# A change to a kernel

A Trainium2 kernel in Tile. Each change is traced through the code before it is run; then its result is given, and at the end why.

## The inputs

From the reference program:

~~~python
D_MODEL = 1024
BATCH = 1
SEQ = 1024
DEPTH = 2
MIX_WIDTH = D_MODEL
A_HEADS = 4
A_HEAD_DIM = MIX_WIDTH // 2 // A_HEADS
A_WIDTH = A_HEADS * A_HEAD_DIM
B_HEADS = 4
B_HEAD_DIM = MIX_WIDTH // 2 // B_HEADS
B_WIDTH = B_HEADS * B_HEAD_DIM
IN_AB = A_WIDTH + 2 * B_WIDTH
CONV_WIDTH = 31
POOL_WINDOWS = (2, 4, 8, 16)
C_GROUPS = len(POOL_WINDOWS)
C_GROUP_DIM = D_MODEL // C_GROUPS
D_FF = int(math.ceil((8 * D_MODEL / 3) / 256) * 256)
N_EVEN = (DEPTH + 1) // 2
N_ODD = DEPTH // 2
RMS_EPS = 1e-6
LN_EPS = 1e-5
kernel_name = "hybrid_fnet_conformer_poolformer_encoder"
_drawn_inputs = setup_inputs
def setup_inputs(seed: int = 0) -> dict:
    key = jax.random.key(seed)
    ks = jax.random.split(key, 20)
    f32 = jnp.float32
    nrm = lambda k, shape, fan_in: jax.random.normal(k, shape, f32) * (fan_in ** -0.5)
    gain = lambda k, shape: 1.0 + 0.05 * jax.random.normal(k, shape, f32)
    return {
        "x": jax.random.normal(ks[0], (BATCH, SEQ, D_MODEL), f32),
        "norm_mix_g": gain(ks[1], (DEPTH, D_MODEL)),
        "norm_ffn_g": gain(ks[2], (DEPTH, D_MODEL)),
        "w_in_ab": nrm(ks[3], (N_EVEN, D_MODEL, IN_AB), D_MODEL),
        "fnet_map": nrm(ks[4], (N_EVEN, A_HEADS, A_HEAD_DIM, A_HEAD_DIM), A_HEAD_DIM),
        "conv_w": nrm(ks[5], (N_EVEN, CONV_WIDTH, B_WIDTH), CONV_WIDTH),
        "conv_b": 0.02 * jax.random.normal(ks[6], (N_EVEN, B_WIDTH), f32),
        "conv_ln_g": gain(ks[7], (N_EVEN, B_WIDTH)),
        "conv_ln_b": 0.02 * jax.random.normal(ks[8], (N_EVEN, B_WIDTH), f32),
        "w_out_ab": nrm(ks[9], (N_EVEN, MIX_WIDTH, D_MODEL), MIX_WIDTH),
        "pool_map": nrm(ks[10], (N_ODD, C_GROUPS, C_GROUP_DIM, C_GROUP_DIM), C_GROUP_DIM),
        "pool_scale": 1.0 + 0.1 * jax.random.normal(ks[11], (N_ODD, D_MODEL), f32),
        "ffn_w_gate": nrm(ks[12], (DEPTH, D_MODEL, D_FF), D_MODEL),
        "ffn_w_up": nrm(ks[13], (DEPTH, D_MODEL, D_FF), D_MODEL),
        "ffn_w_down": nrm(ks[14], (DEPTH, D_FF, D_MODEL), D_FF),
        "final_g": gain(ks[15], (D_MODEL,)),
    }
def setup_inputs(seed=0):
    import zlib
    import numpy as np
    out = dict(_drawn_inputs(seed))
    spreads = {}
    factors = {'conv_b': 3.744, 'conv_ln_b': 7.314}
    for name, (base, spread) in spreads.items():
        noise = np.random.default_rng([zlib.crc32(name.encode()), seed]).standard_normal(out[name].shape)
        drawn = base * np.exp(spread * noise) if base else spread * noise
        out[name] = __import__('jax').numpy.asarray(drawn.astype(out[name].dtype))
    for name, factor in factors.items():
        out[name] = (out[name] * factor).astype(out[name].dtype)
    return out
~~~

## The kernel

This version passes the check below.

~~~python
import math
from contextlib import ExitStack
import numpy as np
import concourse.bass as bass
import concourse.tile as tile
from concourse import mybir
from concourse._compat import with_exitstack
F32 = mybir.dt.float32
F32R = mybir.dt.float32r
AF = mybir.ActivationFunctionType
ALU = mybir.AluOpType
PSUM = bass.MemoryType.PSUM
P = 128
S = 1024
D = 1024
KD = D // P
FF = 2816
NF = FF // P
TH = 512
TAPS = 31
PAD = TAPS // 2
UW = S + 2 * PAD
GROUPS = [4, 4, 4, 4, 4, 2]
WINDOWS = (2, 4, 8, 16)
RMS_EPS = 1e-6
LN_EPS = 1e-5
HALVES = (slice(0, TH), slice(TH, S))
V_MIX, V_FFN, V_FIN, V_CB, V_LG, V_LB, V_PS = 0, 16, 32, 40, 44, 48, 52
NV = 60
@with_exitstack
def trunk(ctx: ExitStack, tc: tile.TileContext, xT, vecs, cw, w_in, w_out, fmap, pmap,
          wg, wu, wd, cen_m, dft_h, dft_l, seq_h, seq_l, out):
    nc = tc.nc
    const = ctx.enter_context(tc.tile_pool(name="const", bufs=1))
    psum = ctx.enter_context(tc.tile_pool(name="psum", bufs=1, space=PSUM))
    arena = ctx.enter_context(tc.tile_pool(name="arena", bufs=1))
    def big(name, dt=F32, shape=(P, 1024)):
        return arena.tile(list(shape), dt, tag="big", name=name, bufs=30)
    def wide(name, cols=UW, dt=F32):
        return arena.tile([P, cols], dt, tag="wide", name=name, bufs=4)
    def half(name, dt=F32):
        return arena.tile([P, TH], dt, tag="half", name=name, bufs=8)
    def small(name, dt=F32):
        return arena.tile([P, TH], dt, tag="ln", name=name, bufs=4)
    def bank(tag="ps"):
        return psum.tile([P, TH], F32, tag=tag, name=tag, bufs=4 if tag == "ps" else 2)
    TT = nc.vector.tensor_tensor
    STT = nc.vector.scalar_tensor_tensor
    vec = const.tile([P, NV], F32, name="vec")
    nc.gpsimd.dma_start(vec, vecs)
    cwt = const.tile([P, 4, TAPS], F32, name="cwt")
    nc.gpsimd.dma_start(cwt, cw)
    ones = const.tile([P, P], F32, name="ones")
    nc.vector.memset(ones, 1.0 / P)
    onesd = const.tile([P, P], F32, name="onesd")
    nc.vector.memset(onesd, 1.0 / D)
    cen = const.tile([P, P], F32, name="cen")
    nc.gpsimd.dma_start(cen, cen_m)
    eps = const.tile([P, 2], F32, name="eps")
    nc.vector.memset(eps[:, 0:1], RMS_EPS)
    nc.vector.memset(eps[:, 1:2], LN_EPS)
    gneg = const.tile([P, NV], F32, name="gneg")
    nc.vector.tensor_scalar(out=gneg, in0=vec, scalar1=-0.5, scalar2=None, op0=ALU.mult)
    def split(hi, lo, src, eng=None):
        nc.scalar.copy(hi, src)
        (eng or nc.vector).tensor_tensor(out=lo, in0=src, in1=hi.bitcast(F32), op=ALU.subtract)
    def mm3(ps, lhs, rhs, start, stop):
        (lh, ll), (rh, rl) = lhs, rhs
        nc.tensor.matmul(ps, lh, rh, start=start, stop=False)
        nc.tensor.matmul(ps, lh, rl, start=False, stop=False)
        nc.tensor.matmul(ps, ll, rh, start=False, stop=stop)
    def load_w(src, cols=1024, eng=None, q=nc.sync):
        raw = arena.tile([P, 1024], F32, tag="raw", name="raw", bufs=2)
        q.dma_start(raw[:, :cols], src)
        wh = arena.tile([P, 1024], F32R, tag="w", name="wh", bufs=6)
        wl = arena.tile([P, 1024], F32R, tag="w", name="wl", bufs=6)
        split(wh[:, :cols], wl[:, :cols], raw[:, :cols], eng)
        return wh, wl
    def wslice(w, i):
        return w[0][:, i * P:(i + 1) * P], w[1][:, i * P:(i + 1) * P]
    def rsqrt2(ps, e, alloc):
        y, v = alloc("y"), alloc("v")
        nc.scalar.activation(y, ps, AF.Abs_reciprocal_sqrt, bias=eps[:, e:e + 1])
        STT(out=v, in0=ps, scalar=(RMS_EPS, LN_EPS)[e], in1=y, op0=ALU.add, op1=ALU.mult)
        TT(out=v, in0=v, in1=y, op=ALU.mult)
        STT(out=v, in0=v, scalar=-3.0, in1=y, op0=ALU.add, op1=ALU.mult)
        return v
    def sq_acc(acc, src, first):
        if first:
            nc.scalar.activation(acc, src, AF.Square)
        else:
            sq = half("sq")
            nc.scalar.activation(sq, src, AF.Square)
            TT(out=acc, in0=acc, in1=sq, op=ALU.add)
    def inv_from(acc):
        ps = bank("lnp")
        nc.tensor.matmul(ps, onesd, acc, start=True, stop=True)
        return rsqrt2(ps, 0, half)
    def inv_rms(xs, t):
        acc = half("acc")
        for k in range(KD):
            sq_acc(acc, xs[k][:, HALVES[t]], k == 0)
        return inv_from(acc)
    gx_h = [big(f"gxh{k}", F32R) for k in range(KD)]
    gx_l = [big(f"gxl{k}", F32R) for k in range(KD)]
    xin = [big(f"xin{k}") for k in range(KD)]
    def load_x(t, eng):
        for k in range(KD):
            eng.dma_start(xin[k][:, HALVES[t]], xT[k][:, HALVES[t]])
        return [xin[k][:, HALVES[t]] for k in range(KD)]
    def split_x(t, xin):
        hs = HALVES[t]
        for k in range(KD):
            g = gneg[:, V_MIX + k:V_MIX + k + 1]
            nc.scalar.activation(gx_h[k][:, hs], xin[k], AF.Copy, scale=g)
            STT(out=gx_l[k][:, hs], in0=xin[k], scalar=g, in1=gx_h[k][:, hs].bitcast(F32),
                op0=ALU.mult, op1=ALU.subtract)
    def acc_x(xin):
        acc = half("acc")
        for k in range(KD):
            sq_acc(acc, xin[k], k == 0)
        return acc
    def in_w(m, q=nc.sync):
        return load_w(w_in[m], q=q)
    def in_mm(w, t):
        ps = bank()
        for k in range(KD):
            mm3(ps, wslice(w, k), (gx_h[k][:, HALVES[t]], gx_l[k][:, HALVES[t]]), k == 0, k == KD - 1)
        return ps
    invs = [None, None]
    us = [wide(f"u{c}") for c in range(4)]
    for u in us:
        nc.gpsimd.memset(u[:, 0:PAD], 0.0)
        nc.gpsimd.memset(u[:, PAD + S:UW], 0.0)
    def vg(c, t, wv, wgt):
        vg_evac(c, t, in_mm(wv, t), in_mm(wgt, t))
    def vg_evac(c, t, pv, pg):
        vt, g = half("vt"), half("g")
        TT(out=vt, in0=pv, in1=invs[t], op=ALU.mult)
        TT(out=g, in0=pg, in1=invs[t], op=ALU.mult)
        nc.scalar.activation(g, g, AF.Sigmoid)
        TT(out=us[c][:, PAD + t * TH:PAD + (t + 1) * TH], in0=vt, in1=g, op=ALU.mult)
    xin0 = load_x(0, nc.sync)
    wv = in_w(4, nc.scalar)
    split_x(0, xin0)
    pv = [in_mm(wv, 0)]
    wgt = in_w(8, nc.scalar)
    xin1 = load_x(1, nc.sync)
    pg = [in_mm(wgt, 0)]
    acc = acc_x(xin0)
    split_x(1, xin1)
    invs[0] = inv_from(acc)
    pv.append(in_mm(wv, 1))
    acc = acc_x(xin1)
    pg.append(in_mm(wgt, 1))
    invs[1] = inv_from(acc)
    for t in range(2):
        vg_evac(0, t, pv[t], pg[t])
    for c in range(1, 4):
        w1 = in_w(4 + c), in_w(8 + c)
        for t in range(2):
            vg(c, t, *w1)
    df_hl = half("df_hl", F32R)
    df_h, df_l = df_hl[:, 0:2 * P], df_hl[:, 2 * P:4 * P]
    nc.gpsimd.dma_start(df_h, dft_h)
    nc.gpsimd.dma_start(df_l, dft_l)
    fm_h, fm_l = load_w(fmap, 512)
    tb_h = [big(f"tbh{i}", F32R, (P, 2, 4, P)) for i in range(2)]
    tb_l = [big(f"tbl{i}", F32R, (P, 2, 4, P)) for i in range(2)]
    for i in range(2):
        ps = bank()
        mm3(ps, (df_h[:, i * P:(i + 1) * P], df_l[:, i * P:(i + 1) * P]),
            (fm_h[:, :512], fm_l[:, :512]), True, True)
        psv = ps.rearrange("p (h e) -> p h e", h=4)
        for hh in range(2):
            pv = psv[:, 2 * hh:2 * hh + 2, :]
            nc.scalar.copy(tb_h[hh][:, :, i, :], pv)
            TT(out=tb_l[hh][:, :, i, :], in0=pv, in1=tb_h[hh][:, :, i, :].bitcast(F32), op=ALU.subtract)
    for dst in tb_h + tb_l:
        nc.vector.tensor_scalar(out=dst[:, :, 2:4, :], in0=dst[:, :, 0:2, :].bitcast(F32),
                                scalar1=-1.0, scalar2=None, op0=ALU.mult)
    sq_h, sq_l = [None] * 4, [None] * 4
    def load_seq(c):
        sq_h[c], sq_l[c] = big(f"sqh{c}", F32R), big(f"sql{c}", F32R)
        nc.gpsimd.dma_start(sq_h[c], seq_h[c])
        nc.gpsimd.dma_start(sq_l[c], seq_l[c])
    load_seq(0)
    load_seq(1)
    z_h, z_l = [], []
    for h in range(4):
        w = in_w(h)
        at = big("at")
        for t in range(2):
            TT(out=at[:, HALVES[t]], in0=in_mm(w, t), in1=invs[t], op=ALU.mult)
        zs = half("zs")
        z_h.append(big("zh", F32R))
        z_l.append(big("zl", F32R))
        q = [at[:, a * 256:(a + 1) * 256] for a in range(4)]
        z0, z1 = zs[:, 0:256], zs[:, 256:512]
        TT(out=z0, in0=q[0], in1=q[2], op=ALU.add)
        TT(out=z1, in0=q[1], in1=q[3], op=ALU.add)
        TT(out=q[0], in0=q[0], in1=q[2], op=ALU.subtract)
        TT(out=q[1], in0=q[1], in1=q[3], op=ALU.subtract)
        TT(out=q[2], in0=z0, in1=z1, op=ALU.add)
        TT(out=q[3], in0=z0, in1=z1, op=ALU.subtract)
        split(z_h[h], z_l[h], at)
    load_seq(2)
    load_seq(3)
    PLAN = ([(2, 1)], [(0, 1), (1, 2)], [(3, 1)], [(0, 1), (1, 0)])
    yb_h = [big(f"ybh{k}", F32R) for k in range(4)] + [None] * 4
    yb_l = [big(f"ybl{k}", F32R) for k in range(4)] + [None] * 4
    for cp in range(2):
        for h in range(4):
            yv_h = yb_h[h].rearrange("p (d c) -> p c d", c=4)
            yv_l = yb_l[h].rearrange("p (d c) -> p c d", c=4)
            wcs = []
            for c in (2 * cp, 2 * cp + 1):
                ps = bank()
                psv = ps.rearrange("p (j n) -> p j n", j=2)
                for j in range(2):
                    n = len(PLAN[c])
                    for i, (zi, tb) in enumerate(PLAN[c]):
                        o = zi * 256 + j * P
                        rhs = tuple(tt[h // 2][:, h % 2, tb:tb + 2, :].rearrange("p a e -> p (a e)")
                                    for tt in (tb_h, tb_l))
                        mm3(psv[:, j, :], (z_h[h][:, o:o + P], z_l[h][:, o:o + P]), rhs, i == 0, i == n - 1)
                wh, wl = half("wch", F32R), half("wcl", F32R)
                nc.scalar.copy(wh, ps)
                TT(out=wl, in0=ps, in1=wh.bitcast(F32), op=ALU.subtract)
                wcs.append((wh, wl))
            ps = bank()
            psv = ps.rearrange("p (c n) -> p c n", c=2)
            for ci, (wh, wl) in enumerate(wcs):
                c = 2 * cp + ci
                n = 0
                for j in range(2):
                    for r in range(2):
                        o = (j * 2 + r) * P
                        g = (r * 2 + j) * 256
                        mm3(psv[:, ci, :], (wh[:, o:o + P], wl[:, o:o + P]),
                            (sq_h[c][:, g:g + 256], sq_l[c][:, g:g + 256]), n == 0, n == 3)
                        n += 1
            nc.scalar.copy(yv_h[:, 2 * cp:2 * cp + 2, :], psv)
            TT(out=yv_l[:, 2 * cp:2 * cp + 2, :], in0=psv,
               in1=yv_h[:, 2 * cp:2 * cp + 2, :].bitcast(F32), op=ALU.subtract)
    xs = [big(f"x{k}") for k in range(KD)]
    for k in range(KD):
        nc.sync.dma_start(xs[k], xT[k])
    def op_one(hf, w, m, t):
        ks = range(4 * hf, 4 * hf + 4)
        ps = bank()
        for k in ks:
            mm3(ps, wslice(w, (k % 4) * 2 + m % 2),
                (yb_h[k][:, HALVES[t]], yb_l[k][:, HALVES[t]]), k == ks[0], k == ks[-1])
        TT(out=xs[m][:, HALVES[t]], in0=ps, in1=xs[m][:, HALVES[t]], op=ALU.add)
    for mp in range(4):
        w = load_w(w_out[mp])
        for m in (2 * mp, 2 * mp + 1):
            for t in range(2):
                op_one(0, w, m, t)
    def conv_dve(c):
        acc = psum.tile([P, S], F32, tag="acc", name="acc", bufs=1)
        cv = []
        for i in range(TAPS - 1):
            wv = cwt[:, c, i:i + 1]
            src = us[c][:, i:i + S]
            if i == 0:
                nc.vector.tensor_scalar(out=acc, in0=src, scalar1=wv,
                                        scalar2=vec[:, V_CB + c:V_CB + c + 1],
                                        op0=ALU.mult, op1=ALU.add)
            else:
                STT(out=acc, in0=src, scalar=wv, in1=acc, op0=ALU.mult, op1=ALU.add)
        for t in range(2):
            cv.append(arena.tile([P, TH], F32, tag="cv", name="cv", bufs=4))
            o = TAPS - 1 + t * TH
            STT(out=cv[t], in0=us[c][:, o:o + TH], scalar=cwt[:, c, TAPS - 1:TAPS],
                in1=acc[:, HALVES[t]], op0=ALU.mult, op1=ALU.add)
        return cv
    def conv_pool(c):
        cv = []
        for t in range(2):
            a = arena.tile([P, TH], F32, tag="cv", name="cv", bufs=4)
            cv.append(a)
            for i in range(TAPS):
                wv = cwt[:, c, i:i + 1]
                src = us[c][:, i + t * TH:i + (t + 1) * TH]
                if i == 0:
                    nc.gpsimd.tensor_scalar(out=a, in0=src, scalar1=wv,
                                            scalar2=vec[:, V_CB + c:V_CB + c + 1],
                                            op0=ALU.mult, op1=ALU.add)
                else:
                    pr = arena.tile([P, TH], F32, tag="pr", name="pr", bufs=2)
                    nc.gpsimd.tensor_scalar(out=pr, in0=src, scalar1=wv, scalar2=None, op0=ALU.mult)
                    nc.gpsimd.tensor_tensor(out=a, in0=a, in1=pr, op=ALU.add)
        return cv
    def conv_ln(c, cv):
        yb_h[4 + c], yb_l[4 + c] = big(f"ybh{4 + c}", F32R), big(f"ybl{4 + c}", F32R)
        for t in range(2):
            hs = HALVES[t]
            ps = bank("lnp")
            nc.tensor.matmul(ps, cen, cv[t], start=True, stop=True)
            sq = small("sq")
            nc.scalar.activation(sq, ps, AF.Square)
            ps2 = bank("lnp")
            nc.tensor.matmul(ps2, ones, sq, start=True, stop=True)
            rs = rsqrt2(ps2, 1, small)
            TT(out=rs, in0=ps, in1=rs, op=ALU.mult)
            sv = small("sv")
            nc.scalar.activation(sv, rs, AF.Silu, bias=vec[:, V_LB + c:V_LB + c + 1],
                                 scale=gneg[:, V_LG + c:V_LG + c + 1])
            split(yb_h[4 + c][:, hs], yb_l[4 + c][:, hs], sv)
    cvs = [conv_pool(0)] + [None] * 3
    for c in range(1, 4):
        cvs[c] = conv_dve(c)
        conv_ln(c, cvs[c])
        if c == 1:
            conv_ln(0, cvs[0])
    for t in range(2):
        for mp in range(4):
            w = load_w(w_out[4 + mp])
            for m in (2 * mp, 2 * mp + 1):
                op_one(1, w, m, t)
    def ffn(layer):
        h_h = [big(f"hh{k}", F32R) for k in range(KD)]
        h_l = [big(f"hl{k}", F32R) for k in range(KD)]
        gcol = V_FFN + 8 * layer
        for t in range(2):
            inv = inv_rms(xs, t)
            for k in range(KD):
                hf = half("hf")
                STT(out=hf, in0=xs[k][:, HALVES[t]], scalar=gneg[:, gcol + k:gcol + k + 1],
                    in1=inv, op0=ALU.mult, op1=ALU.mult)
                split(h_h[k][:, HALVES[t]], h_l[k][:, HALVES[t]], hf)
        acts = {}
        def gate_up(f):
            g_w = load_w(wg[layer, f])
            u_w = load_w(wu[layer, f])
            alloc = wide if f % 4 == 0 else big
            a_h, a_l = alloc("ah", dt=F32R), alloc("al", dt=F32R)
            acts[f] = (a_h, a_l)
            for t in range(2):
                hs = HALVES[t]
                pg, pu = bank(), bank()
                for ps, w in ((pg, g_w), (pu, u_w)):
                    for k in range(KD):
                        mm3(ps, wslice(w, k), (h_h[k][:, hs], h_l[k][:, hs]), k == 0, k == KD - 1)
                s = half("s")
                nc.scalar.activation(s, pg, AF.Silu)
                TT(out=s, in0=pu, in1=s, op=ALU.mult)
                split(a_h[:, hs], a_l[:, hs], s)
        offs = [sum(GROUPS[:i]) for i in range(len(GROUPS))]
        def down(gi):
            gk = GROUPS[gi]
            base = offs[gi] * P * D
            def wload(mp):
                n = P * gk * 256
                src = wd[layer, base + mp * n:base + (mp + 1) * n].rearrange("(p q) -> p q", p=P)
                return load_w(src, gk * 256)
            def one(w, m, t):
                hs = HALVES[t]
                ps = bank()
                for i in range(gk):
                    a_h, a_l = acts[offs[gi] + i]
                    mm3(ps, wslice(w, i * 2 + m % 2), (a_h[:, hs], a_l[:, hs]), i == 0, i == gk - 1)
                TT(out=xs[m][:, hs], in0=ps, in1=xs[m][:, hs], op=ALU.add)
            if gi == len(GROUPS) - 1:
                for t in range(2):
                    for mp in range(4):
                        w = wload(mp)
                        for m in (2 * mp, 2 * mp + 1):
                            one(w, m, t)
            else:
                for mp in range(4):
                    w = wload(mp)
                    for m in (2 * mp, 2 * mp + 1):
                        for t in range(2):
                            one(w, m, t)
        ends = {offs[i] + GROUPS[i] - 1: i for i in range(len(GROUPS))}
        for f in range(NF):
            gate_up(f)
            if f - 1 in ends:
                down(ends[f - 1])
        down(len(GROUPS) - 1)
    ffn(0)
    invs = [inv_rms(xs, t) for t in range(2)]
    M = 8
    HW = S + 2 * M
    for g, w in enumerate(WINDOWS):
        pw = load_w(pmap[g], 512)
        pairs = []
        for kk in range(2):
            k = 2 * g + kk
            hp = wide("hp", HW)
            nc.gpsimd.memset(hp[:, 0:M], 0.0)
            nc.gpsimd.memset(hp[:, M + S:HW], 0.0)
            for t in range(2):
                STT(out=hp[:, M + t * TH:M + (t + 1) * TH], in0=xs[k][:, HALVES[t]],
                    scalar=gneg[:, V_MIX + 8 + k:V_MIX + 8 + k + 1], in1=invs[t],
                    op0=ALU.mult, op1=ALU.mult)
            cur, width, step = hp, HW, 1
            while step < w:
                nxt = wide("pw", HW)
                width -= step
                TT(out=nxt[:, 0:width], in0=cur[:, 0:width], in1=cur[:, step:step + width], op=ALU.add)
                cur, step = nxt, 2 * step
            off = M - w // 2
            d = big("pd")
            hv = hp[:, M:M + S]
            STT(out=d, in0=cur[:, off:off + S], scalar=1.0 / w, in1=hv, op0=ALU.mult, op1=ALU.subtract)
            for pos in list(range(w // 2)) + list(range(S - w // 2 + 1, S)):
                cnt = min(pos + w // 2, S) - max(pos - w // 2, 0)
                STT(out=d[:, pos:pos + 1], in0=cur[:, off + pos:off + pos + 1], scalar=1.0 / cnt,
                    in1=hv[:, pos:pos + 1], op0=ALU.mult, op1=ALU.subtract)
            dh, dl = big("dh", F32R), big("dl", F32R)
            split(dh, dl, d)
            pairs.append((dh, dl))
        for mi in range(2):
            m = 2 * g + mi
            for t in range(2):
                hs = HALVES[t]
                ps = bank()
                for kk in range(2):
                    mm3(ps, wslice(pw, kk * 2 + mi), (pairs[kk][0][:, hs], pairs[kk][1][:, hs]),
                        kk == 0, kk == 1)
                STT(out=xs[m][:, hs], in0=ps, scalar=vec[:, V_PS + m:V_PS + m + 1], in1=xs[m][:, hs],
                    op0=ALU.mult, op1=ALU.add)
    ffn(1)
    for t in range(2):
        hs = HALVES[t]
        inv = inv_rms(xs, t)
        for k in range(KD):
            o = half("o")
            STT(out=o, in0=xs[k][:, hs], scalar=gneg[:, V_FIN + k:V_FIN + k + 1], in1=inv,
                op0=ALU.mult, op1=ALU.mult)
            nc.sync.dma_start(out[k][:, hs], o)
def _round_f32r(a):
    b = np.ascontiguousarray(a, np.float32).view(np.uint32).astype(np.uint64)
    b = (b + 0x7FF + ((b >> 12) & 1)) & 0xFFFFF000
    return b.astype(np.uint32).view(np.float32)
def _pair(a):
    hi = _round_f32r(a.astype(np.float32))
    return hi, (a.astype(np.float32) - hi).astype(np.float32)
def _tables():
    i = np.arange(P)
    ang = 2.0 * np.pi * np.outer(i, i) / P
    norm = 1.0 / math.sqrt(S * P)
    dft = np.concatenate([np.sin(ang), np.cos(ang)], 1)
    b = np.arange(256)
    d = np.arange(256)
    blocks = []
    for c in range(4):
        th = 2.0 * np.pi * ((np.outer(b, 4 * d + c)) % S) / S
        for fn in (np.cos, np.sin):
            m = fn(th) * norm
            for j in range(2):
                blocks.append(m[j * P:(j + 1) * P])
    seq = np.concatenate(blocks, 1).reshape(P, 4, 1024).transpose(1, 0, 2)
    return _pair(dft) + _pair(seq)
def _cols(v):
    return np.ascontiguousarray(v.reshape(-1, P).T)
def kernel(**inputs):
    import concourse.bacc as _bacc
    from concourse.bass_utils import run_bass_kernel_spmd as _run
    f = {k: np.ascontiguousarray(v) for k, v in inputs.items()}
    a = {}
    a["xT"] = np.ascontiguousarray(f["x"][0].T).reshape(KD, P, S)
    a["vecs"] = np.concatenate(
        [_cols(f["norm_mix_g"]), _cols(f["norm_ffn_g"]), _cols(f["final_g"]), _cols(f["conv_b"]),
         _cols(f["conv_ln_g"]), _cols(f["conv_ln_b"]), _cols(f["pool_scale"])], 1)
    a["cw"] = np.ascontiguousarray(f["conv_w"][0].reshape(TAPS, 4, P).transpose(2, 1, 0))
    def tiles(w, mw):
        k, m = w.shape
        return np.ascontiguousarray(
            w.reshape(k // P, P, m // mw, mw).transpose(2, 1, 0, 3)).reshape(m // mw, P, k // P * mw)
    a["w_in"] = tiles(f["w_in_ab"][0], P)
    wo = f["w_out_ab"][0]
    a["w_out"] = np.concatenate([tiles(wo[:512], 256), tiles(wo[512:], 256)], 0)
    a["fmap"] = np.ascontiguousarray(f["fnet_map"][0].transpose(1, 0, 2)).reshape(P, 512)
    a["pmap"] = np.stack([tiles(f["pool_map"][0, g], 256)[0] for g in range(4)])
    a["wg"] = np.stack([tiles(f["ffn_w_gate"][l], P) for l in range(2)])
    a["wu"] = np.stack([tiles(f["ffn_w_up"][l], P) for l in range(2)])
    wd = []
    for l in range(2):
        parts, o = [], 0
        for g in GROUPS:
            parts.append(tiles(f["ffn_w_down"][l, o * P:(o + g) * P], 256).reshape(-1))
            o += g
        wd.append(np.concatenate(parts))
    a["wd"] = np.stack(wd)
    a["cen"] = (np.eye(P) - 1.0 / P).astype(np.float32)
    a["dft_h"], a["dft_l"], a["seq_h"], a["seq_l"] = _tables()
    nc = _bacc.Bacc("TRN2", target_bir_lowering=False, num_devices=1)
    arrays, args = {}, []
    for name, v in a.items():
        v = np.ascontiguousarray(v)
        arrays[f"in_{name}"] = v
        args.append(nc.dram_tensor(f"in_{name}", v.shape, mybir.dt.from_np(v.dtype), kind="ExternalInput").ap())
    args.append(nc.dram_tensor("out_0", (KD, P, S), F32, kind="ExternalOutput").ap())
    with tile.TileContext(nc) as tc:
        trunk(tc, *args)
    r = _run(nc, [arrays], core_ids=[0])
    got = np.asarray(r.results[0]["out_0"]).reshape(D, S)
    return np.ascontiguousarray(got.T).reshape(1, S, D)
~~~

## The check

Each version is built for the chip and then run in the instruction-level simulator with its race detector on. The run must end, and the outputs must be finite and agree with the reference within bounds. A version can fail by a data race, a semaphore race, a deadlock, NaN or inf, wrong values, a read of memory that it has not written, or a refusal by the build. The simulator fills memory that was never written with NaN and refuses most reads of bytes that still belong to an earlier tile. Tile gives a tile its slot at its first write; tiles of one tag take their slots in the order in which the code first writes them, while other ready work may be reordered; a deadlock over slots is found when the kernel is built.

## Change 1, to the kernel above

~~~diff
--- before.py
+++ after.py
@@ -20,7 +20,8 @@
 TAPS = 31
 PAD = TAPS // 2
 UW = S + 2 * PAD
-GROUPS = [4, 4, 4, 4, 4, 2]
+WW = 1056
+GROUPS = [6, 6, 6, 4]
 WINDOWS = (2, 4, 8, 16)
 RMS_EPS = 1e-6
 LN_EPS = 1e-5
@@ -29,17 +30,18 @@
 NV = 60
 @with_exitstack
 def trunk(ctx: ExitStack, tc: tile.TileContext, xT, vecs, cw, w_in, w_out, fmap, pmap,
-          wg, wu, wd, cen_m, dft_h, dft_l, seq_h, seq_l, out):
+          wg, wu, wd, cen_m, pcnt, dft_h, dft_l, seq_h, seq_l, out):
     nc = tc.nc
     const = ctx.enter_context(tc.tile_pool(name="const", bufs=1))
+    dram = ctx.enter_context(tc.tile_pool(name="dram", bufs=1, space=bass.MemoryType.DRAM))
     psum = ctx.enter_context(tc.tile_pool(name="psum", bufs=1, space=PSUM))
     arena = ctx.enter_context(tc.tile_pool(name="arena", bufs=1))
     def big(name, dt=F32, shape=(P, 1024)):
-        return arena.tile(list(shape), dt, tag="big", name=name, bufs=30)
-    def wide(name, cols=UW, dt=F32):
-        return arena.tile([P, cols], dt, tag="wide", name=name, bufs=4)
+        return arena.tile(list(shape), dt, tag="big", name=name, bufs=29)
+    def wide(name, cols=1024, dt=F32):
+        return arena.tile([P, WW], dt, tag="wide", name=name, bufs=4)[:, :cols]
     def half(name, dt=F32):
-        return arena.tile([P, TH], dt, tag="half", name=name, bufs=8)
+        return arena.tile([P, TH], dt, tag="half", name=name, bufs=7)
     def small(name, dt=F32):
         return arena.tile([P, TH], dt, tag="ln", name=name, bufs=4)
     def bank(tag="ps"):
@@ -54,6 +56,9 @@
     nc.vector.memset(ones, 1.0 / P)
     onesd = const.tile([P, P], F32, name="onesd")
     nc.vector.memset(onesd, 1.0 / D)
+    pc = const.tile([P, 4 * 2 * 2 * 8], F32, name="pc")
+    nc.gpsimd.dma_start(pc, pcnt)
+    hsave = const.tile([P, KD, 16], F32, name="hsave")
     cen = const.tile([P, P], F32, name="cen")
     nc.gpsimd.dma_start(cen, cen_m)
     eps = const.tile([P, 2], F32, name="eps")
@@ -64,22 +69,28 @@
     def split(hi, lo, src, eng=None):
         nc.scalar.copy(hi, src)
         (eng or nc.vector).tensor_tensor(out=lo, in0=src, in1=hi.bitcast(F32), op=ALU.subtract)
+    marks = [(0, None)]
+    def paced(ins, rows):
+        mark = next((m for n, m in marks if n >= rows), marks[-1][1])
+        tc.add_manual_dep(ins.ins, mark.ins.name, mybir.DependencyInfo(
+            mybir.DependencyClass.Sync, mybir.DependencyReason.DATA), reason="pace")
     def mm3(ps, lhs, rhs, start, stop):
         (lh, ll), (rh, rl) = lhs, rhs
         nc.tensor.matmul(ps, lh, rh, start=start, stop=False)
         nc.tensor.matmul(ps, lh, rl, start=False, stop=False)
-        nc.tensor.matmul(ps, ll, rh, start=False, stop=stop)
-    def load_w(src, cols=1024, eng=None, q=nc.sync):
+        mm = nc.tensor.matmul(ps, ll, rh, start=False, stop=stop)
+        marks.append((marks[-1][0] + 3 * ps.free_size(), mm))
+    def wtile(name):
+        return arena.tile([P, 1024], F32R, tag="w", name=name, bufs=6)
+    def load_w(src, cols=1024, eng=None, q=nc.sync, alloc=wtile):
         raw = arena.tile([P, 1024], F32, tag="raw", name="raw", bufs=2)
         q.dma_start(raw[:, :cols], src)
-        wh = arena.tile([P, 1024], F32R, tag="w", name="wh", bufs=6)
-        wl = arena.tile([P, 1024], F32R, tag="w", name="wl", bufs=6)
+        wh, wl = alloc("wh"), alloc("wl")
         split(wh[:, :cols], wl[:, :cols], raw[:, :cols], eng)
         return wh, wl
     def wslice(w, i):
         return w[0][:, i * P:(i + 1) * P], w[1][:, i * P:(i + 1) * P]
-    def rsqrt2(ps, e, alloc):
-        y, v = alloc("y"), alloc("v")
+    def rsqrt2(ps, e, y, v):
         nc.scalar.activation(y, ps, AF.Abs_reciprocal_sqrt, bias=eps[:, e:e + 1])
         STT(out=v, in0=ps, scalar=(RMS_EPS, LN_EPS)[e], in1=y, op0=ALU.add, op1=ALU.mult)
         TT(out=v, in0=v, in1=y, op=ALU.mult)
@@ -89,13 +100,13 @@
         if first:
             nc.scalar.activation(acc, src, AF.Square)
         else:
-            sq = half("sq")
+            sq = half("sq")[:, :src.shape[-1]]
             nc.scalar.activation(sq, src, AF.Square)
             TT(out=acc, in0=acc, in1=sq, op=ALU.add)
     def inv_from(acc):
         ps = bank("lnp")
         nc.tensor.matmul(ps, onesd, acc, start=True, stop=True)
-        return rsqrt2(ps, 0, half)
+        return rsqrt2(ps, 0, half("y"), half("v"))
     def inv_rms(xs, t):
         acc = half("acc")
         for k in range(KD):
@@ -128,7 +139,7 @@
             mm3(ps, wslice(w, k), (gx_h[k][:, HALVES[t]], gx_l[k][:, HALVES[t]]), k == 0, k == KD - 1)
         return ps
     invs = [None, None]
-    us = [wide(f"u{c}") for c in range(4)]
+    us = [wide(f"u{c}", UW) for c in range(4)]
     for u in us:
         nc.gpsimd.memset(u[:, 0:PAD], 0.0)
         nc.gpsimd.memset(u[:, PAD + S:UW], 0.0)
@@ -156,6 +167,7 @@
     invs[1] = inv_from(acc)
     for t in range(2):
         vg_evac(0, t, pv[t], pg[t])
+    u0_rows = marks[-1][0]
     for c in range(1, 4):
         w1 = in_w(4 + c), in_w(8 + c)
         for t in range(2):
@@ -258,181 +270,264 @@
         for m in (2 * mp, 2 * mp + 1):
             for t in range(2):
                 op_one(0, w, m, t)
-    def conv_dve(c):
+    def cv_half():
+        return arena.tile([P, TH], F32, tag="cv", name="cv", bufs=6)
+    def tap(c, i, t=None):
+        o, n = (i, S) if t is None else (i + t * TH, TH)
+        return us[c][:, o:o + n], cwt[:, c, i:i + 1]
+    def conv_dve(c, halves, taps, rest=(None, None)):
         acc = psum.tile([P, S], F32, tag="acc", name="acc", bufs=1)
-        cv = []
-        for i in range(TAPS - 1):
-            wv = cwt[:, c, i:i + 1]
-            src = us[c][:, i:i + S]
-            if i == 0:
-                nc.vector.tensor_scalar(out=acc, in0=src, scalar1=wv,
-                                        scalar2=vec[:, V_CB + c:V_CB + c + 1],
-                                        op0=ALU.mult, op1=ALU.add)
-            else:
-                STT(out=acc, in0=src, scalar=wv, in1=acc, op0=ALU.mult, op1=ALU.add)
-        for t in range(2):
-            cv.append(arena.tile([P, TH], F32, tag="cv", name="cv", bufs=4))
-            o = TAPS - 1 + t * TH
-            STT(out=cv[t], in0=us[c][:, o:o + TH], scalar=cwt[:, c, TAPS - 1:TAPS],
-                in1=acc[:, HALVES[t]], op0=ALU.mult, op1=ALU.add)
-        return cv
-    def conv_pool(c):
-        cv = []
-        for t in range(2):
-            a = arena.tile([P, TH], F32, tag="cv", name="cv", bufs=4)
-            cv.append(a)
-            for i in range(TAPS):
-                wv = cwt[:, c, i:i + 1]
-                src = us[c][:, i + t * TH:i + (t + 1) * TH]
+        cv = [cv_half() for _ in range(2)]
+        for t in halves:
+            dst = acc if t is None else acc[:, HALVES[t]]
+            for i in range(taps):
+                src, wv = tap(c, i, t)
                 if i == 0:
-                    nc.gpsimd.tensor_scalar(out=a, in0=src, scalar1=wv,
+                    nc.vector.tensor_scalar(out=dst, in0=src, scalar1=wv,
                                             scalar2=vec[:, V_CB + c:V_CB + c + 1],
                                             op0=ALU.mult, op1=ALU.add)
                 else:
+                    STT(out=dst, in0=src, scalar=wv, in1=dst, op0=ALU.mult, op1=ALU.add)
+            for h in (range(2) if t is None else (t,)):
+                if rest[h] is None:
+                    src, wv = tap(c, taps, h)
+                    STT(out=cv[h], in0=src, scalar=wv, in1=acc[:, HALVES[h]], op0=ALU.mult, op1=ALU.add)
+                else:
+                    TT(out=cv[h], in0=acc[:, HALVES[h]], in1=rest[h], op=ALU.add)
+        return cv
+    def conv_pool(c, taps, rows, step, bias):
+        cv = []
+        for t in range(2):
+            a = cv_half()
+            cv.append(a)
+            for i in taps:
+                src, wv = tap(c, i, t)
+                if i == taps[0]:
+                    ins = nc.scalar.activation(a, src, AF.Identity, scale=wv, bias=bias)
+                else:
                     pr = arena.tile([P, TH], F32, tag="pr", name="pr", bufs=2)
-                    nc.gpsimd.tensor_scalar(out=pr, in0=src, scalar1=wv, scalar2=None, op0=ALU.mult)
+                    ins = nc.scalar.activation(pr, src, AF.Copy, scale=wv)
                     nc.gpsimd.tensor_tensor(out=a, in0=a, in1=pr, op=ALU.add)
-        return cv
+                paced(ins, rows)
+                rows += step
+        return cv, rows
     def conv_ln(c, cv):
         yb_h[4 + c], yb_l[4 + c] = big(f"ybh{4 + c}", F32R), big(f"ybl{4 + c}", F32R)
+        a, b = [small("lna") for _ in range(2)], [small("lnb") for _ in range(2)]
+        for t in range(2):
+            ps = bank("lnp")
+            nc.tensor.matmul(ps, cen, cv[t], start=True, stop=True)
+            nc.scalar.activation(a[t], ps, AF.Square)
+            nc.scalar.copy(cv[t], ps)
+        for t in range(2):
+            ps = bank("lnp")
+            nc.tensor.matmul(ps, ones, a[t], start=True, stop=True)
+            rsqrt2(ps, 1, a[t], b[t])
+            TT(out=b[t], in0=cv[t], in1=b[t], op=ALU.mult)
         for t in range(2):
             hs = HALVES[t]
-            ps = bank("lnp")
-            nc.tensor.matmul(ps, cen, cv[t], start=True, stop=True)
-            sq = small("sq")
-            nc.scalar.activation(sq, ps, AF.Square)
-            ps2 = bank("lnp")
-            nc.tensor.matmul(ps2, ones, sq, start=True, stop=True)
-            rs = rsqrt2(ps2, 1, small)
-            TT(out=rs, in0=ps, in1=rs, op=ALU.mult)
-            sv = small("sv")
-            nc.scalar.activation(sv, rs, AF.Silu, bias=vec[:, V_LB + c:V_LB + c + 1],
+            nc.scalar.activation(a[t], b[t], AF.Silu, bias=vec[:, V_LB + c:V_LB + c + 1],
                                  scale=gneg[:, V_LG + c:V_LG + c + 1])
-            split(yb_h[4 + c][:, hs], yb_l[4 + c][:, hs], sv)
-    cvs = [conv_pool(0)] + [None] * 3
-    for c in range(1, 4):
-        cvs[c] = conv_dve(c)
-        conv_ln(c, cvs[c])
-        if c == 1:
-            conv_ln(0, cvs[0])
-    for t in range(2):
+            split(yb_h[4 + c][:, hs], yb_l[4 + c][:, hs], a[t])
+    DT = 16
+    cv0, rows = conv_pool(0, range(TAPS), u0_rows, 3500, vec[:, V_CB:V_CB + 1])
+    rest3, rows = conv_pool(3, range(DT, TAPS), rows, 4000, 0.0)
+    cv1 = conv_dve(1, (None,), TAPS - 1)
+    conv_ln(1, cv1)
+    conv_ln(0, cv0)
+    cv2 = conv_dve(2, (None,), TAPS - 1)
+    conv_ln(2, cv2)
+    cv3 = conv_dve(3, (0, 1), DT, rest3)
+    conv_ln(3, cv3)
+    turn = [0]
+    def pair():
+        turn[0] += 1
+        i = turn[0] % 4
+        if i == 3:
+            ps = psum.tile([P, 2 * TH], F32, tag="acc", name="acc", bufs=1)
+            return ps[:, :TH], ps[:, TH:]
+        tag = "lnp" if i == 2 else "ps"
+        return bank(tag), bank(tag)
+    def single():
+        turn[0] += 1
+        return bank(("ps", "lnp", "ps")[turn[0] % 3])
+    a_dram = [[dram.tile([P, S], F32, name=f"a{layer}_{f}") for f in range(NF)] for layer in range(2)]
+    def norm(lo, hi):
+        n = hi - lo
+        acc = half("acc")
+        for k in range(KD):
+            sq_acc(acc[:, :n], xs[k][:, lo:hi], k == 0)
+        ps = bank("lnp")[:, :n]
+        nc.tensor.matmul(ps, onesd, acc[:, :n], start=True, stop=True)
+        return rsqrt2(ps, 0, half("y")[:, :n], half("v")[:, :n])
+    def h_make(layer, hs_, t):
+        inv = norm(t * TH, (t + 1) * TH)
+        gcol = V_FFN + 8 * layer
+        for k in range(KD):
+            hf = half("hf")
+            STT(out=hf, in0=xs[k][:, HALVES[t]], scalar=gneg[:, gcol + k:gcol + k + 1],
+                in1=inv, op0=ALU.mult, op1=ALU.mult)
+            split(hs_[0][k][:, HALVES[t]], hs_[1][k][:, HALVES[t]], hf)
+    def gu_w(layer, f, **kw):
+        return load_w(wg[layer, f], **kw), load_w(wu[layer, f], **kw)
+    def gate_up(layer, f, hs_, ws, ts):
+        for t in ts:
+            hs = HALVES[t]
+            banks = pair()
+            for ps, w in zip(banks, ws):
+                for k in range(KD):
+                    mm3(ps, wslice(w, k), (hs_[0][k][:, hs], hs_[1][k][:, hs]), k == 0, k == KD - 1)
+            a = half("s")
+            nc.scalar.activation(a, banks[0], AF.Silu)
+            TT(out=a, in0=banks[1], in1=a, op=ALU.mult)
+            nc.gpsimd.dma_start(a_dram[layer][f][:, hs], a)
+    OFFS = [sum(GROUPS[:i]) for i in range(len(GROUPS))]
+    def load_a(layer, f, alloc):
+        raw = arena.tile([P, 1024], F32, tag="raw", name="raw", bufs=2)
+        nc.sync.dma_start(raw, a_dram[layer][f])
+        ah, al = alloc("ah", dt=F32R), alloc("al", dt=F32R)
+        split(ah, al, raw)
+        return ah, al
+    def wd_src(layer, gi, m):
+        n = P * GROUPS[gi] * P
+        o = OFFS[gi] * P * D + m * n
+        return wd[layer, o:o + n].rearrange("(p q) -> p q", p=P)
+    def down_one(acts, w, m, lo, hi):
+        ps = single()[:, :hi - lo]
+        for i, (ah, al) in enumerate(acts):
+            mm3(ps, wslice(w, i), (ah[:, lo:hi], al[:, lo:hi]), i == 0, i == len(acts) - 1)
+        TT(out=xs[m][:, lo:hi], in0=ps, in1=xs[m][:, lo:hi], op=ALU.add)
+    def down(layer, blocks, after_block):
+        last = len(GROUPS) - 1
+        def alloc_of(gi, i):
+            return wide if gi % 2 != layer and gi < 3 and i < 2 else big
+        acts = [load_a(layer, i, alloc_of(0, i)) for i in range(GROUPS[0])]
+        for gi in range(last):
+            nxt = []
+            for m in range(KD):
+                w = load_w(wd_src(layer, gi, m), GROUPS[gi] * P)
+                for t in range(2):
+                    down_one(acts, w, m, t * TH, (t + 1) * TH)
+                if m >= 1 and len(nxt) < GROUPS[gi + 1]:
+                    i = len(nxt)
+                    nxt.append(load_a(layer, OFFS[gi + 1] + i, alloc_of(gi + 1, i)))
+            acts = nxt
+        n = GROUPS[last] * P
+        ws = []
+        for m in range(KD):
+            both = big("wres", dt=F32R)
+            raw = arena.tile([P, 1024], F32, tag="raw", name="raw", bufs=2)
+            nc.sync.dma_start(raw[:, :n], wd_src(layer, last, m))
+            ws.append((both[:, :n], both[:, n:2 * n]))
+            split(*ws[m], raw[:, :n])
+        for bi, (lo, hi) in enumerate(blocks):
+            for m in range(KD):
+                down_one(acts, ws[m], m, lo, hi)
+            after_block(bi)
+    def h_tiles(n):
+        return [[big(f"h{i}{k}", F32R) if k < n else wide(f"h{i}{k}", dt=F32R) for k in range(KD)]
+                for i in range(2)]
+    def out_b(t):
         for mp in range(4):
-            w = load_w(w_out[4 + mp])
+            w = load_w(w_out[4 + mp], eng=nc.gpsimd)
             for m in (2 * mp, 2 * mp + 1):
                 op_one(1, w, m, t)
-    def ffn(layer):
-        h_h = [big(f"hh{k}", F32R) for k in range(KD)]
-        h_l = [big(f"hl{k}", F32R) for k in range(KD)]
-        gcol = V_FFN + 8 * layer
-        for t in range(2):
-            inv = inv_rms(xs, t)
-            for k in range(KD):
-                hf = half("hf")
-                STT(out=hf, in0=xs[k][:, HALVES[t]], scalar=gneg[:, gcol + k:gcol + k + 1],
-                    in1=inv, op0=ALU.mult, op1=ALU.mult)
-                split(h_h[k][:, HALVES[t]], h_l[k][:, HALVES[t]], hf)
-        acts = {}
-        def gate_up(f):
-            g_w = load_w(wg[layer, f])
-            u_w = load_w(wu[layer, f])
-            alloc = wide if f % 4 == 0 else big
-            a_h, a_l = alloc("ah", dt=F32R), alloc("al", dt=F32R)
-            acts[f] = (a_h, a_l)
-            for t in range(2):
-                hs = HALVES[t]
-                pg, pu = bank(), bank()
-                for ps, w in ((pg, g_w), (pu, u_w)):
-                    for k in range(KD):
-                        mm3(ps, wslice(w, k), (h_h[k][:, hs], h_l[k][:, hs]), k == 0, k == KD - 1)
-                s = half("s")
-                nc.scalar.activation(s, pg, AF.Silu)
-                TT(out=s, in0=pu, in1=s, op=ALU.mult)
-                split(a_h[:, hs], a_l[:, hs], s)
-        offs = [sum(GROUPS[:i]) for i in range(len(GROUPS))]
-        def down(gi):
-            gk = GROUPS[gi]
-            base = offs[gi] * P * D
-            def wload(mp):
-                n = P * gk * 256
-                src = wd[layer, base + mp * n:base + (mp + 1) * n].rearrange("(p q) -> p q", p=P)
-                return load_w(src, gk * 256)
-            def one(w, m, t):
-                hs = HALVES[t]
-                ps = bank()
-                for i in range(gk):
-                    a_h, a_l = acts[offs[gi] + i]
-                    mm3(ps, wslice(w, i * 2 + m % 2), (a_h[:, hs], a_l[:, hs]), i == 0, i == gk - 1)
-                TT(out=xs[m][:, hs], in0=ps, in1=xs[m][:, hs], op=ALU.add)
-            if gi == len(GROUPS) - 1:
-                for t in range(2):
-                    for mp in range(4):
-                        w = wload(mp)
-                        for m in (2 * mp, 2 * mp + 1):
-                            one(w, m, t)
-            else:
-                for mp in range(4):
-                    w = wload(mp)
-                    for m in (2 * mp, 2 * mp + 1):
-                        for t in range(2):
-                            one(w, m, t)
-        ends = {offs[i] + GROUPS[i] - 1: i for i in range(len(GROUPS))}
-        for f in range(NF):
-            gate_up(f)
-            if f - 1 in ends:
-                down(ends[f - 1])
-        down(len(GROUPS) - 1)
-    ffn(0)
-    invs = [inv_rms(xs, t) for t in range(2)]
+    out_b(0)
+    h0 = h_tiles(6)
+    h_make(0, h0, 0)
+    out_b(1)
+    pw = [gu_w(0, f) for f in range(1)]
+    pw.append(gu_w(0, 1, alloc=lambda n: big(n, F32R)))
+    h_make(0, h0, 1)
+    for t in range(2):
+        for f in range(2):
+            gate_up(0, f, h0, pw[f], (t,))
+    for f in range(2, NF):
+        gate_up(0, f, h0, gu_w(0, f), (0, 1))
     M = 8
-    HW = S + 2 * M
-    for g, w in enumerate(WINDOWS):
+    HB = TH + M
+    pcv = pc.rearrange("p (g s c m) -> p g s c m", g=4, s=2, c=2)
+    pinv = {}
+    def pool(t, g, w):
+        hp = wide("hp", 2 * (HB + M)).rearrange("p (c n) -> p c n", c=2)
+        if t == 0:
+            nc.gpsimd.memset(hp[:, :, 0:M], 0.0)
+        else:
+            nc.gpsimd.memset(hp[:, :, HB:HB + M], 0.0)
+            nc.scalar.copy(hp[:, :, 0:2 * M], hsave[:, 2 * g:2 * g + 2, :])
+        for lo, hi in (BLOCKS0[:2] if t == 0 else BLOCKS0[2:]):
+            o = lo + M if t == 0 else lo - (TH - M)
+            for kk in range(2):
+                k = 2 * g + kk
+                STT(out=hp[:, kk, o:o + hi - lo], in0=xs[k][:, lo:hi],
+                    scalar=gneg[:, V_MIX + 8 + k:V_MIX + 8 + k + 1], in1=pinv[lo],
+                    op0=ALU.mult, op1=ALU.mult)
+        if t == 0:
+            nc.scalar.copy(hsave[:, 2 * g:2 * g + 2, :], hp[:, :, TH:TH + 2 * M])
+        cur, width, step = hp, HB + M, 1
+        while step < w:
+            nxt = wide("pw", 2 * (HB + M)).rearrange("p (c n) -> p c n", c=2)
+            width -= step
+            TT(out=nxt[:, :, 0:width], in0=cur[:, :, 0:width], in1=cur[:, :, step:step + width], op=ALU.add)
+            cur, step = nxt, 2 * step
+        off = M - w // 2
+        win, hv = cur[:, :, off:off + TH], hp[:, :, M:M + TH]
+        d = wide("pd", 2 * TH).rearrange("p (c n) -> p c n", c=2)
+        STT(out=d, in0=win, scalar=1.0 / w, in1=hv, op0=ALU.mult, op1=ALU.subtract)
+        e = w // 2 if t == 0 else w // 2 - 1
+        if e:
+            o = 0 if t == 0 else TH - e
+            TT(out=d[:, :, o:o + e], in0=win[:, :, o:o + e], in1=pcv[:, g, t, :, 0:e], op=ALU.mult)
+            TT(out=d[:, :, o:o + e], in0=d[:, :, o:o + e], in1=hv[:, :, o:o + e], op=ALU.subtract)
+        dh, dl = big("dh", F32R, (P, 2, TH)), big("dl", F32R, (P, 2, TH))
+        split(dh, dl, d)
+        return dh, dl
+    def pool_out(t, g, dhl):
         pw = load_w(pmap[g], 512)
-        pairs = []
-        for kk in range(2):
-            k = 2 * g + kk
-            hp = wide("hp", HW)
-            nc.gpsimd.memset(hp[:, 0:M], 0.0)
-            nc.gpsimd.memset(hp[:, M + S:HW], 0.0)
-            for t in range(2):
-                STT(out=hp[:, M + t * TH:M + (t + 1) * TH], in0=xs[k][:, HALVES[t]],
-                    scalar=gneg[:, V_MIX + 8 + k:V_MIX + 8 + k + 1], in1=invs[t],
-                    op0=ALU.mult, op1=ALU.mult)
-            cur, width, step = hp, HW, 1
-            while step < w:
-                nxt = wide("pw", HW)
-                width -= step
-                TT(out=nxt[:, 0:width], in0=cur[:, 0:width], in1=cur[:, step:step + width], op=ALU.add)
-                cur, step = nxt, 2 * step
-            off = M - w // 2
-            d = big("pd")
-            hv = hp[:, M:M + S]
-            STT(out=d, in0=cur[:, off:off + S], scalar=1.0 / w, in1=hv, op0=ALU.mult, op1=ALU.subtract)
-            for pos in list(range(w // 2)) + list(range(S - w // 2 + 1, S)):
-                cnt = min(pos + w // 2, S) - max(pos - w // 2, 0)
-                STT(out=d[:, pos:pos + 1], in0=cur[:, off + pos:off + pos + 1], scalar=1.0 / cnt,
-                    in1=hv[:, pos:pos + 1], op0=ALU.mult, op1=ALU.subtract)
-            dh, dl = big("dh", F32R), big("dl", F32R)
-            split(dh, dl, d)
-            pairs.append((dh, dl))
+        hs = HALVES[t]
         for mi in range(2):
             m = 2 * g + mi
-            for t in range(2):
-                hs = HALVES[t]
-                ps = bank()
-                for kk in range(2):
-                    mm3(ps, wslice(pw, kk * 2 + mi), (pairs[kk][0][:, hs], pairs[kk][1][:, hs]),
-                        kk == 0, kk == 1)
-                STT(out=xs[m][:, hs], in0=ps, scalar=vec[:, V_PS + m:V_PS + m + 1], in1=xs[m][:, hs],
-                    op0=ALU.mult, op1=ALU.add)
-    ffn(1)
-    for t in range(2):
-        hs = HALVES[t]
-        inv = inv_rms(xs, t)
-        for k in range(KD):
-            o = half("o")
-            STT(out=o, in0=xs[k][:, hs], scalar=gneg[:, V_FIN + k:V_FIN + k + 1], in1=inv,
+            ps = single()
+            for kk in range(2):
+                mm3(ps, wslice(pw, kk * 2 + mi), (dhl[0][:, kk, :], dhl[1][:, kk, :]), kk == 0, kk == 1)
+            STT(out=xs[m][:, hs], in0=ps, scalar=vec[:, V_PS + m:V_PS + m + 1], in1=xs[m][:, hs],
+                op0=ALU.mult, op1=ALU.add)
+    BLOCKS0 = [(0, 264), (264, TH + M), (TH + M, S)]
+    h1 = []
+    NP1 = 5
+    def mixer_c(bi):
+        if bi < 2:
+            pinv[BLOCKS0[bi][0]] = norm(*BLOCKS0[bi])
+            return
+        for g, w in enumerate(WINDOWS):
+            pool_out(0, g, pool(0, g, w))
+        h1.extend(h_tiles(8))
+        h_make(1, h1, 0)
+        ws = gu_w(1, 0)
+        pinv[BLOCKS0[2][0]] = norm(*BLOCKS0[2])
+        for f in range(NP1):
+            gate_up(1, f, h1, ws, (0,))
+            if f + 1 < NP1:
+                ws = gu_w(1, f + 1)
+            if f < 4:
+                pool_out(1, f, pool(1, f, WINDOWS[f]))
+            if f == 3:
+                h_make(1, h1, 1)
+    down(0, BLOCKS0, mixer_c)
+    for f in range(NP1):
+        gate_up(1, f, h1, gu_w(1, f), (1,))
+    for f in range(NP1, NF):
+        gate_up(1, f, h1, gu_w(1, f), (0, 1))
+    BLOCKS1 = [(0, TH), (TH, TH + 256), (TH + 256, S)]
+    def final(bi):
+        lo, hi = BLOCKS1[bi]
+        inv = norm(lo, hi)
+        for k in range(KD):
+            o = half("o")[:, :hi - lo]
+            STT(out=o, in0=xs[k][:, lo:hi], scalar=gneg[:, V_FIN + k:V_FIN + k + 1], in1=inv,
                 op0=ALU.mult, op1=ALU.mult)
-            nc.sync.dma_start(out[k][:, hs], o)
+            (nc.sync if k % 2 else nc.scalar).dma_start(out[k][:, lo:hi], o)
+    down(1, BLOCKS1, final)
 def _round_f32r(a):
     b = np.ascontiguousarray(a, np.float32).view(np.uint32).astype(np.uint64)
     b = (b + 0x7FF + ((b >> 12) & 1)) & 0xFFFFF000
@@ -483,11 +578,18 @@
     for l in range(2):
         parts, o = [], 0
         for g in GROUPS:
-            parts.append(tiles(f["ffn_w_down"][l, o * P:(o + g) * P], 256).reshape(-1))
+            parts.append(tiles(f["ffn_w_down"][l, o * P:(o + g) * P], P).reshape(-1))
             o += g
         wd.append(np.concatenate(parts))
     a["wd"] = np.stack(wd)
     a["cen"] = (np.eye(P) - 1.0 / P).astype(np.float32)
+    pcnt = np.zeros((4, 2, 2, 8), np.float32)
+    for g, w in enumerate(WINDOWS):
+        for e in range(w // 2):
+            pcnt[g, 0, :, e] = 1.0 / (e + w // 2)
+        for e in range(w // 2 - 1):
+            pcnt[g, 1, :, e] = 1.0 / (w - 1 - e)
+    a["pcnt"] = np.broadcast_to(pcnt.reshape(1, -1), (P, 128))
     a["dft_h"], a["dft_l"], a["seq_h"], a["seq_l"] = _tables()
     nc = _bacc.Bacc("TRN2", target_bir_lowering=False, num_devices=1)
     arrays, args = {}, []
~~~

### Trace

1. Hunks in order.
- Constants: `WW = 1056`, `GROUPS = [6, 6, 6, 4]`; `big` 30→29 slots, `half` 8→7, `wide` fixed at 1056 columns and sliced; a DRAM pool.
- Const tiles `pc` [P,128] and `hsave` [P,8,16].
- `marks`/`paced`: manual edges from ScalarE taps to matmuls. `load_w` gains `alloc`; `rsqrt2` takes its tiles.
- Convolution: tag `cv` 4→6; ScalarE multiplies taps, GpSimd adds; channel 3 is divided at tap 16; `conv_ln` reuses tag `ln`.
- FFN: activations go to `a_dram` and come back by `load_a`; `down` works by groups and column blocks.
- Pooling runs in token halves; the final norm runs by blocks. Host: `wd` tiled by 128, plus `pcnt`.

2. Space, in bytes per partition. big 29·4096=118784, wide 4·4224=16896, half 7·2048=14336, ln 8192, raw 8192, w 24576, cv 12288, pr 4096: 207360. Consts: vec 240, cwt 496, five tiles of 512 (2560), eps 8, gneg 240: 3544, or 3712 padded to 128. Total at most 211072 against about 208 KiB, the usable size the Trainium skill's SBUF page gives. It fits by about 1,800. PSUM: ps 4, lnp 2, acc 2, making 8 banks.

3. Does 29 `big` slots jam the A branch? Before head 0: gx 16, tb 4, sq 4 = 24, with xin released. Head 0 leaves 26. Head 1 peaks at `at` 27 plus z 28, 29, then falls to 28. Head 2: `at` takes 29, and `zh` has no slot. `at` cannot be released before the split, so something else must free a slot. Head 3's `in_mm(w, t)` writes only ps banks and needs only `w` and `raw`; once both halves run, all 16 gx are free. Two ps banks are free after head 2's `at` is written. No edge leads from head 3's matmuls back to head 2's z. The 30-slot version had one more slot but still needed 31 here, so the same escape applies.

4. `half` at 7: each head of the sequence stage writes four wch/wcl; the next head obtains three and waits for the earlier matmuls. Phase 1 holds two `invs`, acc, sq, y, v at most. No hold-and-wait ring forms.

5. `paced`: does any edge point forward? `marks` holds only matmuls already traced when `conv_pool` runs, and a request beyond the end falls to `marks[-1][1]`. The `(0, None)` entry cannot be selected because `u0_rows` is 4·8·1536=49152. The edge goes from the tap to an older matmul, none of which uses cv or pr.

6. Convolution. Channel 0: taps 0..30, bias once. Channels 1 and 2: taps 0..29 in `acc`, then `tap(c, taps, h)` is tap 30, ending at column 30+1024=1054=UW. Channel 3: DVE 0..15 with bias, `rest3` 16..30 with bias 0.0. Each vector operation has at most one PSUM input. GpSimd touches only SBUF: `a` and `pr`.
cv order: cv0 (2), rest3 (2), cv1 (2) fill six. cv2 follows the LayerNorms of 1 and 0, which release four. cv3 finds slots as well.

7. `conv_ln`: first writes a0, a1, b0, b1 match four ln slots. `nc.scalar.copy(cv[t], ps)` overwrites cv after the matmul that reads it; the copy consumes that matmul's output, and Tile sees the WAR. `rsqrt2(ps, 1, a[t], b[t])` overwrites a after the ones matmul. lnp: two banks, released by the copies, then two more. The result is −2·rsqrt, cancelled by gneg's −0.5.

8. FFN 0 slots. xs 8 + yb4..7 8 + h0 12 big = 28; h0's other four sit in wide, freed by the `us` readers. `pw[1]` needs four big tiles: 32. `out_b(1)` precedes these and frees 8 yb without needing them. `w`: `pw[0]` holds 4 of 6.
`pair()`: ps, lnp, acc, ps; acc's halves are different banks, so the two `start` matmuls do not clear each other's bits.

9. `down(0)`: group 0 takes 12 big once h0 is freed (20). Group 1: 2 wide pairs and 8 big = 28. Group 2: 8+8+12 = 28 after group 0 goes. Group 3: 8+12+8 = 28. `wres` adds 8 after group 2's work, giving 24. Prefetch begins at m=1 and has six turns (m=1..6), enough for six tiles. Blocked `wres` raw tiles come after every group-2 weight load in tag order. Layer 1: h1 16 + xs 8 = 24, plus pool pairs 26 to 28; then group 0 8 big, group 1 12 (28), group 2 8 (28), group 3 24, `wres` waits for group 2. No ring.

10. Who writes `a_dram` before the read? `nc.gpsimd.dma_start(a_dram[layer][f][:, hs], a)` runs for both halves: layer 0 f 0,1 with t separately, f≥2 both; layer 1 f<5 half 0 in `mixer_c`, half 1 after, f≥5 both. These are pool tiles, so Tile tracks the read on sync against them.

11. `wd` index: `tiles(..., P)` gives [8, P, g·128]; `n = P*g*P`, `o = OFFS*P*D + m*n`. Group 3: n=65536, last end 18·131072+8·65536 = 22·131072. Exact. `wres` uses 512+512 columns.

12. Pooling, t=0: index j is token j−8; blocks fill 8..272 and 272..528, zeros 0..8. `hsave` takes 512..528, tokens 504..519. t=1: those go to 0..16, block 3 to `o`=16..520, zeros 520..528. No gap. For w=16 the last sum has width 513 and off=0, window 512. For w=2 off=7, ending at 519 of 527. Counts: left 1/(e+w/2); right starts at S−w/2+1 with w−1, descending. g=0,t=1 has e=0 and is skipped.

13. Does a pool input already contain pool output? `pool_out(0,·)` changes columns 0..511 only; `pinv[520]` and pool 1 read 520 onward, while 504..519 come from `hsave`. Within each half, pool g reads only k=2g, 2g+1. `h_make(1, h1, 1)` is at f==3 after `pool_out(1,3)`, before any t=1 gate. Wide: hp, cur, nxt, then pd; at most four.

14. The w tag in that loop: four for the next `ws`, two for pmap: six exactly, and `gate_up(f+1)` does not need pmap. `pinv` tiles hold at most two of seven half slots.

15. Forecast. No fault was followed to a failure. Less certain are the builder calls `add_manual_dep` and `free_size`, and F32R output on GpSimd, which the Trainium skill does not settle. The riskiest new access is `hp`'s halo at t=1, closed by `nc.scalar.copy(hp[:, :, 0:2 * M], hsave[...])`; the tightest slots are head 2's, opened by head 3's matmuls. A pass is expected.

Verdict before the run: it passes the check (chance of passing: 80 in 100).

### Result

The version passed the check.

## Why change 1 passed

A near version deadlocked:

~~~text
DeadlockException: Deadlock detected!
Tile al_5708 (needed by I-5710, InstTensorTensor from kernel.py::71) is waiting for a slot of tag 'big' of pool 'arena' (bufs=29); all of that tag's slots are held by ah_5371, ah_5377, ah_5383, ah_5389, ah_5395, ah_5401, ah_5499, ah_5551, ah_5603, ah_5655, ah_5707, al_5372, al_5378, al_5384, al_5390, al_5396, al_5402, al_5500, al_5552, al_5604, al_5656, x0_1503, x1_1504, x2_1505, x3_1506, x4_1507, x5_1508, x6_1509, x7_1510.
Tile raw_5763 (needed by I-5764, InstDMACopy from kernel.py::87) is waiting for a slot of tag 'raw' (without tag= or offset=, a tile's tag is its name) of pool 'arena' (bufs=2); all of that tag's slots are held by raw_5705, raw_5757.
[cut]
~~~

From that version to this one:

~~~diff
--- before.py
+++ after.py
@@ -401,5 +401,5 @@
         last = len(GROUPS) - 1
         def alloc_of(gi, i):
-            return wide if layer and gi % 2 == 0 and i < 2 else big
+            return wide if gi % 2 != layer and gi < 3 and i < 2 else big
         acts = [load_a(layer, i, alloc_of(0, i)) for i in range(GROUPS[0])]
         for gi in range(last):
~~~

The place where it could most easily break is prefetching in `down`: two groups of activations sit beside the eight `xs` tiles in tag `big` (29 slots). The line that keeps it is `return wide if gi % 2 != layer and gi < 3 and i < 2 else big`. In layer 0 it puts two of group 1's pairs in `wide`: 8 + 12 + 8 = 28. Group 2 beside group 1 is 8 + 8 + 12 = 28, and group 3 beside group 2 is 8 + 12 + 8 = 28.

The near version's `layer and ...` gave layer 0 no wide tiles: groups 0 and 1 needed 8 + 12 + 12 = 32. Its message shows exactly that: x0 to x7, twelve tiles spaced by six ids (`ah_5371` to `al_5402`, likely group 0), and nine spaced by 52 (likely group 1), 29 in all. `al_5708` waits for group 0 to go. That needs the m=7 weights, likely `raw_5763`, while both `raw` slots are held, likely by the fifth and sixth prefetches. Layer 1 is the same in both versions.

The rule comes from the message and code: a tile needing a slot whose release lies behind its own wait, when nothing else can free a slot of its tag, deadlocks at build, with no program for a chip.

The trace in hindsight. Step 9 decided it: its first two 28s for layer 0 are the counts that the near version breaks (both become 32; group 3's stays 28), though it does not quote `alloc_of`. Its "has six turns (m=1..6)" is false: `if m >= 1` inside `range(KD)` gives seven, m=1..7, of which at most six are used; the conclusion stands. Step 4's "two `invs`, acc, sq, y, v at most" leaves out `vt` and `g`, which `vg_evac` also takes from `half`. The other numbers recount, including 211072 bytes and head 2's 31 tiles. The pass settles step 15's doubts on `add_manual_dep`, `free_size` and F32R output on GpSimd for builder and simulator only; a chip was not run. Step 3's escape held in the build.

To carry over. When a change prefetches a next group of tiles while the current group is live, add both groups and the resident tiles per tag for each layer and group, and check whether the loads that would free the current group queue behind the blocked prefetch in a staging tag.
